# A change to a kernel

A Trainium2 kernel in raw Bass. Each change is traced through the code before it is run; then its result is given, and at the end why.

## The inputs

From the reference program:

~~~python
D_MODEL = 1024
BATCH = 1
SEQ = 512
DEPTH = 1
CTX_LEN = 256
GRID_W = 64
ATTN_HEADS = 8
ATTN_KV_HEADS = 2
ATTN_GROUP = ATTN_HEADS // ATTN_KV_HEADS
HEAD_DIM = 128
ROPE_AXIS_DIM = HEAD_DIM // 2
ROPE_THETA = 10000.0
Q_BLOCK = 128
GDN_HEADS = 8
GDN_DK = 128
GDN_DV = 128
GDN_CHUNK = 64
SHORT_CONV = 3
D_FF = 2816
FFN_CONV = 3
NORM_EPS = 1e-6
ATTN_Q_W = ATTN_HEADS * HEAD_DIM
ATTN_KV_W = ATTN_KV_HEADS * HEAD_DIM
GDN_QK_W = GDN_HEADS * GDN_DK
GDN_V_W = GDN_HEADS * GDN_DV
GDN_CONV_W = 2 * GDN_QK_W + GDN_V_W
IN_SPLITS = (ATTN_KV_W, ATTN_KV_W, GDN_CONV_W, 2 * GDN_HEADS, 2 * GDN_HEADS, ATTN_Q_W, GDN_V_W, 2 * D_MODEL)
CTX_COLS = 2 * ATTN_KV_W + GDN_CONV_W + 4 * GDN_HEADS
IN_COLS = CTX_COLS + ATTN_Q_W + GDN_V_W + 2 * D_MODEL
DEPTH_2 = 2
CHUNK = 64
D_MIX = D_MODEL
POOL_WIDTH = D_MIX // 4
DIFF_WIDTH = D_MIX // 2
GLA_WIDTH = D_MIX // 4
POOL_WINDOWS = (2, 4, 8, 16)
POOL_GROUPS = len(POOL_WINDOWS)
POOL_GDIM = POOL_WIDTH // POOL_GROUPS
EPS = 1e-6
def setup_inputs(seed=0):
    out = dict(first_inputs(seed))
    for name, value in second_inputs(seed + 1).items():
        if name != "x":
            out[name + "_2"] = value
    return out
def setup_inputs(seed=0):
    import zlib
    import numpy as np
    out = dict(_drawn_inputs(seed))
    spreads = {}
    factors = {'q_norm_w': 8.0,
     'k_norm_w': 8.0,
     'gdn_norm_w': 5.855,
     'ffn_conv_b': 4.752,
     'diff_lq2_2': 5.708,
     'gla_b_gate_2': 3.51,
     'gla_norm_g_2': 3.23}
    for name, (base, spread) in spreads.items():
        noise = np.random.default_rng([zlib.crc32(name.encode()), seed]).standard_normal(out[name].shape)
        drawn = base * np.exp(spread * noise) if base else spread * noise
        out[name] = jnp.asarray(drawn.astype(out[name].dtype))
    for name, factor in factors.items():
        out[name] = (out[name] * factor).astype(out[name].dtype)
    return out
~~~

## The kernel

This version passes the check below. Parts that the changes do not touch are left out, as marked.

~~~python
from contextlib import ExitStack, nullcontext
import concourse.bass as bass
import numpy as np
from concourse import mybir
F32 = mybir.dt.float32
F32R = mybir.dt.float32r
ALU = mybir.AluOpType
ACT = mybir.ActivationFunctionType
AX_X = mybir.AxisListType.X
P = 128
D = 1024
KD = D // P
LAT, CTX = 512, 256
TOK = LAT + CTX
TT, TL = TOK // P, LAT // P
EPS = 1e-6
HD = 128
HEADS, KV_HEADS = 8, 2
GROUP = HEADS // KV_HEADS
# ... lines 20 to 40 left out
    at = 0
# ... lines 42 to 50 left out
def _table_columns():
    at = 0
    for name, n in (("ones", P), ("ident", P), ("eps", 1), ("sel", 15), ("le", P), ("ge", P), ("lt", P), ("gt", P),
# ... lines 54 to 62 left out
def shape_tables():
# ... lines 64 to 96 left out
    put("eps", np.full((P, 1), EPS))
# ... lines 98 to 108 left out
    def one(self):
        self.total += 1
        return self.sem, 1
# ... lines 112 to 114 left out
    def at(self, n):
        return self.sem, self.base + n
def build(nc, t_vecs, t_mats, t_tabs, t_rope, t_x, t_w, out):
    with ExitStack() as top:
        signals = {}
        def sig(name):
            if name not in signals:
                signals[name] = Signal(top.enter_context(nc.semaphore(name)))
            return signals[name]
# ... lines 124 to 152 left out
        ps = top.enter_context(nc.psum_tensor("ps", [P, 8, 512], F32))
        def vec(name, i=0, n=1):
            return vecs[:, VEC[name] + i:VEC[name] + i + n]
        def tab(name, i=0, n=P):
            return tabs[:, TAB[name] + i:TAB[name] + i + n]
        ident, ones = tab("ident"), tab("ones")
# ... lines 159 to 164 left out
        first = [t_w["mod_first"][2 * g + half] for p in range(KD // 2) for g in (p, KD // 2 + p) for half in range(2)]
# ... lines 166 to 187 left out
        at = {"issued": 0, "used": 0, "hi": 0, "lo": 0}
# ... lines 189 to 247 left out
        def mod_rows(pe, half, dst):
            w = unit(pe)
            for k in range(4):
                mm = nc.tensor.matmul(dst[32 * k:32 * k + 32, :], cs[:, 4 * half + k, :],
                                      w[:, k * 2 * P:(k + 1) * 2 * P], start=half == 0, stop=half == 1)
            mm.then_inc(*unit_used.one())
        norm_in = [sig(f"norm_in{k}") for k in range(KD)]
        def stage_modulation(x, h, scratch, sq_scratch, spare):
            sq_ok, add_ok, sum_ok, root_ok, rstd_ok = (sig("norm_sq"), sig("o_ss"), sig("norm_sum"), sig("norm_root"),
# ... lines 257 to 259 left out
            sq = [flat[:, i * TOK:(i + 1) * TOK] for i in range(3)]
            acc, r = flat[:, 3 * TOK:4 * TOK], flat[:, 4 * TOK:4 * TOK + TT]
# ... lines 262 to 269 left out
            sums = pair(2)[:, 1024 - TT:1024]
# ... lines 271 to 273 left out
            with stage_block() as block:
# ... lines 275 to 294 left out
                def _(act):
# ... lines 296 to 298 left out
                    def h_high_part(k):
                        for p, (a, b) in enumerate(parts):
                            act.wait_ge(*h_whole.at(2 * k + p + 1))
                            nc.scalar.activation(h[0][:, k, a:b], whole[:, k % 2, a:b], ACT.Identity,
                                                 bias=mod[:, k, p:p + 1]).then_inc(*h_hi.one())
# ... lines 304 to 309 left out
                    for k in range(KD):
# ... lines 311 to 313 left out
                        nc.scalar.activation(sq[k % 3] if k else acc, x[:, k, :], ACT.Square).then_inc(*sq_ok.one())
# ... lines 315 to 317 left out
                    nc.scalar.activation(r, sums, ACT.Sqrt, scale=1.0 / D, bias=tab("eps", 0, 1)).then_inc(*root_ok.one())
# ... lines 319 to 329 left out
                def _(pe):
                    def mod_columns(i):
                        pe.wait_ge(*rows_ok.at(i + 1))
                        for c in range(2):
                            mm = nc.tensor.matmul(bank(i)[:, 2 * P + 2 * c:2 * P + 2 * c + 2],
                                                  rows[:, i, c * P:(c + 1) * P], tab("sel", 0, 2), start=True, stop=True)
# ... lines 336 to 338 left out
                    for i in range(n_groups):
# ... lines 340 to 344 left out
                        for half in range(2):
                            mod_rows(pe, half, bank(i)[:, 0:2 * P])
                        if i in (2, 3):
                            mod_columns(i - 2)
                        if i == 3:
                            pe.wait_ge(*add_ok.at(KD - 1))
                            for t in range(TT):
# ... lines 352 to 355 left out
                            for t in range(TT):
# ... lines 357 to 373 left out
                def _(dve):
                    def bias(p):
# ... lines 376 to 396 left out
                    for k in range(1, KD):
# ... lines 398 to 400 left out
                        nc.vector.tensor_tensor(acc, acc, sq[k % 3], ALU.add).then_inc(*add_ok.one())
                    dve.wait_ge(*root_ok.at(1))
                    nc.vector.reciprocal(r, r).then_inc(*rstd_ok.one())
                    dve.wait_ge(*row_ok.at(1))
                    for k in range(KD):
                        if k % 2 == 0:
                            bias(k // 2)
# ... lines 408 to 422 left out
                    sums_of_squares(pe)
            return mm
        def stage_attn_inputs(h, q, kk, vtok, spare, t1, rope, q_ss):
            evac = sig("gemm_evac")
            rope_in, sq_ok, ss_ok, root_ok = sig("rope_in"), sig("qk_sq"), sig("qk_ss"), sig("qk_root")
            rs_ok, n_ok, rot_ok = sig("qk_rstd"), sig("qk_normed"), sig("qk_rot")
            cos_ok, sin_ok, done = sig("qk_cos"), sig("qk_sin"), sig("qk_done")
# ... lines 430 to 435 stand in the diff
                with stage_block() as block:
                    @block.sync
                    def _(sp):
                        sp.dma_start(rope[:], t_rope).then_inc(*rope_in.dma())
                        stream_weights(sp, 1 + n_items)
                    @block.tensor
                    def _(pe):
                        pe.wait_ge(*sig("tabs_rest").at(0))
                        for a in range(2):
                            w = unit(pe)
                            product_tok(pe, w, h, lambda t: ps[:, 2 + t, 0:KV_HEADS * P], TT, KV_HEADS * P, k0=4 * a,
                                        nk=4, start=a == 0, stop=a == 1).then_inc(*unit_used.one())
                        for n in range(n_items + 2):
# ... lines 449 to 452 left out
                            if 1 <= n <= n_items:
                                i = n - 1
                                pe.wait_ge(*sq_ok.at(i + 1))
                                if 0 < i <= KV_HEADS:
                                    pe.wait_ge(*root_ok.at(i))
                                if i < KV_HEADS:
                                    for a, b in ((0, LAT), (LAT, TOK)):
                                        mm = nc.tensor.matmul(pair(2)[:, a:b], ones, sq[:, i % 2, a:b],
# ... lines 461 to 468 stand in the diff
                                      (n - 2,) if n > 1 else ()):
                                if i >= n_items:
                                    continue
                                if i < KV_HEADS:
                                    pe.wait_ge(*n_ok.at(i + 1))
                                else:
                                    pe.wait_ge(*evac.at(i + 2))
                                if i > 1:
                                    pe.wait_ge(*sin_ok.at(i - 1))
                                nc.tensor.matmul(ps[:, 6 + i % 2, :], tab("rot"), items[i][0][:, 0:LAT],
                                                 start=True, stop=True).then_inc(*rot_ok.one())
                    @block.scalar
                    def _(act):
                        split_hi(act, 0)
                        for n in range(n_items + 1):
                            if n == 1:
# ... lines 485 to 488 left out
                                nc.scalar.copy(vtok, ps[:, 2:2 + TT, 0:KV_HEADS * P]).then_inc(*evac.one())
                            if n < n_items:
# ... lines 491 to 493 left out
                                if n > 1:
                                    act.wait_ge(*ss_ok.at(n - 1))
                                nc.scalar.activation(sq[:, n % 2, 0:m], pair(n % 2)[:, 0:m],
                                                     ACT.Square).then_inc(*sq_ok.one())
                                if n < KV_HEADS:
                                    mm = nc.scalar.copy(src, pair(n % 2)[:, 0:m])
# ... lines 500 to 505 stand in the diff
                                act.wait_ge(*ss_ok.at(i + 1))
# ... lines 507 to 519 stand in the diff
                                i = n - 1
                                src, m, gain = items[i]
                                dve.wait_ge(*root_ok.at(i + 1))
                                nc.vector.reciprocal(root[:, i % 2, 0:m], root[:, i % 2, 0:m]).then_inc(*rs_ok.one())
                                dve.wait_ge(*rs_ok.at(i + 1))
                                nc.vector.scalar_tensor_tensor(out=src, in0=src, scalar=vec(gain),
                                                               in1=root[:, i % 2, 0:m], op0=ALU.mult,
                                                               op1=ALU.mult).then_inc(*n_ok.one())
                            for i in ((n - 2, n - 1) if n - 1 == KV_HEADS else (n - 1,) if n - 1 > KV_HEADS else
                                      (n - 2,) if n > 1 else ()):
                                if i >= n_items:
                                    continue
                                dve.wait_ge(*rot_ok.at(i + 1))
                                if i > 1:
                                    dve.wait_ge(*done.at(i - 1))
# ... lines 535 to 544 stand in the diff
                        for i in range(n_items):
                            x = items[i][0][:, 0:LAT]
                            pool.wait_ge(*rot_ok.at(i + 1))
                            nc.gpsimd.tensor_tensor(x, x, rope[:, 0:LAT], ALU.mult).then_inc(*cos_ok.one())
                            pool.wait_ge(*cos_ok.at(i + 1))
                            pool.wait_ge(*sin_ok.at(i + 1))
                            nc.gpsimd.tensor_tensor(x, x, t1[:, i % 2, :], ALU.add).then_inc(*done.one())
            stage_end()
        def stage_attention(q, kk, vtok, pt, spill, q_scale):
            s_ok, max_ok, nmax_ok, exp_ok, rinv_ok = (sig("score_done"), sig("max_done"), sig("nmax_done"),
                                                      sig("exp_done"), sig("rinv_done"))
            p_ok, t_ok, tev, pv_ok, o_ok = (sig("prob_done"), sig("probT_done"), sig("probT_evac"),
                                            sig("pv_done"), sig("pv_evac"))
            spilled = [sig("attn_spilled0"), sig("attn_spilled1")]
            n_items = HEADS * TL
            rotated, q_made = sig("qk_done"), sig("qk_rstd")
            with ExitStack() as s:
# ... lines 562 to 568 left out
                with stage_block() as block:
                    @block.sync
                    def _(sp):
                        stream_weights(sp, 0)
                        for h in range(HEADS):
# ... lines 574 to 576 left out
                    def _(pe):
                        def scores(i):
                            h, t = divmod(i, TL)
# ... lines 580 to 583 left out
                            if t == 0:
                                pe.wait_ge(*rotated.at(h + 1 - HEADS))
                            for a, b in ((0, LAT), (LAT, TOK)):
                                mm = nc.tensor.matmul(pair(i % 2)[:, a:b], q[:, h, t * P:(t + 1) * P],
                                                      kk[:, h // GROUP, a:b], start=True, stop=True)
# ... lines 589 to 591 left out
                        pe.wait_ge(*sig("qk_root").at(0))
                        pe.wait_ge(*sig("qk_sin").at(0))
                        for i in range(n_items):
                            h, t = divmod(i, TL)
                            if i + 2 < n_items:
                                scores(i + 2)
                            pe.wait_ge(*p_ok.at(i + 1))
                            if i > 0:
                                pe.wait_ge(*tev.at(i))
                            for k in range(TT):
                                mm = nc.tensor.transpose(pt_bank[:, k * P:(k + 1) * P],
# ... lines 603 to 615 stand in the diff
                        def maximum(i):
                            dve.wait_ge(*s_ok.at(i + 1))
                            nc.vector.reduce_max(mx[:, i:i + 1], pair(i % 2)[:, 0:TOK], AX_X).then_inc(*max_ok.one())
                            dve.wait_ge(*max_ok.at(i + 1))
                            nc.vector.tensor_scalar(nmx[:, i:i + 1], mx[:, i:i + 1], q_scale[:, i:i + 1], -1.0,
                                                    ALU.mult, ALU.mult).then_inc(*nmax_ok.one())
# ... lines 622 to 627 stand in the diff
                            dve.wait_ge(*rinv_ok.at(i + 1))
                            nc.vector.tensor_scalar(pr[:, i % 2, :], pr[:, i % 2, :], rinv[:, i:i + 1], None,
                                                    ALU.mult).then_inc(*p_ok.one())
                            if i + 2 < n_items:
                                maximum(i + 2)
                        split_lo(dve, 0)
                    @block.scalar
                    def _(act):
                        def exponentials(i):
# ... lines 637 to 639 left out
                            nc.scalar.activation(pr[:, i % 2, :], pair(i % 2)[:, 0:TOK], ACT.Exp, scale=q_scale[:, i:i + 1],
                                                 bias=nmx[:, i:i + 1],
                                                 accum_out=rsum[:, i:i + 1]).then_inc(*exp_ok.one())
                        exponentials(0)
                        for i in range(n_items):
                            h, t = divmod(i, TL)
# ... lines 646 to 650 left out
                            nc.scalar.copy(pt[:, :, t * P:(t + 1) * P],
                                           pt_bank[:, 0:TOK].rearrange("p (k c) -> p k c", c=P)).then_inc(*tev.one())
# ... lines 653 to 659 left out
        def stage_gdn(h, q, kk, v, beta, log_a, o_tok, spill, small):
            sq_ok, ss_ok, root_ok, rs_ok, scaled = (sig("qk_sq"), sig("qk_ss"), sig("qk_root"),
                                                    sig("qk_rstd"), sig("qk_normed"))
            sq, root = (o_tok[:].rearrange("p t n -> p (t n)")[:, a * 2 * TOK:(a + 1) * 2 * TOK]
# ... lines 664 to 705 left out
            G, STEPS, CS = 4, TT, CTX // P
# ... lines 707 to 719 left out
            def pieces():
                for s in range(PIECES, (STEPS + 1) * PIECES + LAG):
                    for d in range(2):
                        n, k = divmod(s - LAG * d, PIECES)
# ... lines 724 to 729 left out
            with ExitStack() as s:
# ... lines 731 to 813 left out
                with stage_block() as block:
# ... lines 815 to 832 left out
                    def _(pool):
                        def decay_operand(n, g):
                            m = rows(tab("gt" if g < 2 else "lt"))
# ... lines 836 to 918 left out
                    def _(act):
# ... lines 920 to 926 left out
                        def scaled_ks(t, g):
                            act.wait_ge(*pKS.at(n_of(t, g)))
                            for h in range(QUAD):
                                mm = nc.scalar.activation(Bh("X", g)[:, h, :], by_head(own(g))[:, h, :],
                                                          ACT.Copy, scale=one_col(be, t, g, h))
                            mm.then_inc(*aKS.one())
                        def k_decayed(n, g):
# ... lines 934 to 936 left out
                            for h in range(QUAD):
                                mm = nc.scalar.activation(Bh("kd", g)[:, h, :], by_head(own(g))[:, h, :],
                                                          ACT.Copy, scale=one_col(facs(1), n, g, h))
                            mm.then_inc(*aKD.one())
                        def identity(n, d):
# ... lines 942 to 944 left out
                            nc.scalar.copy(by_head(tp[:, d, :], GH), tab("ident32", 0, B32).unsqueeze(1)
# ... lines 946 to 984 left out
                        nc.scalar.activation(gt[:, 2, :], gt[:, 1, :], ACT.Exp, scale=-1.0).then_inc(*ga_ok.one())
                        nc.scalar.activation(gt[:, 5, 0:16], vec("a_log", 0, 16), ACT.Exp).then_inc(*ga_ok.one())
                        act.wait_ge(*ga_ok.at(3))
                        nc.scalar.activation(gt[:, 3, :], gt[:, 2, :], ACT.Ln, bias=1.0).then_inc(*ga_ok.one())
                        for d in range(2):
                            nc.scalar.copy(mask_r[:, d, :], tab("ge" if d else "le")).then_inc(*masks_made.one())
# ... lines 991 to 998 left out
                        for n in range(n_items):
# ... lines 1000 to 1010 left out
                            if 0 <= i < n_unit:
                                act.wait_ge(*ss_ok.at(i + 1))
                                if i > 1:
                                    act.wait_ge(*scaled.at(i - 1))
                                nc.scalar.activation(root[:, i % 2, 0:width(i)], sum_pair(i)[:, 0:width(i)], ACT.Sqrt,
                                                     bias=tab("eps", 0, 1)).then_inc(*root_ok.one())
                            i = n - 1
                            if 0 <= i < n_unit:
                                if i > 1:
                                    act.wait_ge(*ss_ok.at(i - 1))
                                act.wait_ge(*silu_ok.at(i + 1))
                                nc.scalar.activation(sq[:, i % 2, 0:width(i)], dst[i][:, 0:width(i)],
                                                     ACT.Square).then_inc(*sq_ok.one())
                            if n == N_LAST - 1:
                                act.wait_ge(*sums_ok.at(1))
                                nc.scalar.activation(fac[:].rearrange("p a b -> p (a b)"), ps[:, 3, 0:6 * TT * GH],
# ... lines 1027 to 1081 left out
                    def _(dve):
# ... lines 1083 to 1107 left out
                        def masked_scores(n, g):
# ... lines 1109 to 1113 left out
                            nc.vector.tensor_tensor(Bh("Pt", g), by_head(own(g)), rows(tab("le" if g < 2 else "ge")),
# ... lines 1115 to 1121 left out
                        def y_masked(d, name, lev):
                            m = tab(name, lev * B32 // 2, B32 // 2).unsqueeze(1)
# ... lines 1124 to 1139 left out
                        def one_off(n, d):
                            m = tab("one_up" if d else "one_lo", 0, B32 // 2).unsqueeze(1)
# ... lines 1142 to 1211 left out
                        nc.vector.tensor_tensor(gv[0], raw[:, 1], vec("dt_bias", 0, 16).unsqueeze(1)
                                                .to_broadcast([P, TT, 16]), ALU.add).then_inc(*gd_ok.one())
# ... lines 1214 to 1223 left out
                        for d in range(2):
                            nc.vector.scalar_tensor_tensor(
                                out=log_a[:, d], in0=gv[4][:, :, 8 * d:8 * d + 8], scalar=-1.0,
                                in1=gt[:, 5, 8 * d:8 * d + 8].unsqueeze(1).to_broadcast([P, TT, 8]),
                                op0=ALU.mult, op1=ALU.mult).then_inc(*gd_ok.one())
                        for n in range(n_items):
# ... lines 1230 to 1245 left out
                            if 0 <= i < n_unit:
                                x, r = dst[i][:, 0:width(i)], root[:, i % 2, 0:width(i)]
                                dve.wait_ge(*root_ok.at(i + 1))
                                nc.vector.reciprocal(r, r).then_inc(*rs_ok.one())
                                dve.wait_ge(*rs_ok.at(i + 1))
                                nc.vector.scalar_tensor_tensor(out=x, in0=x, scalar=HD ** -0.5 if i < GH else 1.0,
# ... lines 1252 to 1350 left out
                    def _(pe):
# ... lines 1352 to 1458 left out
                        def decay(n, g):
# ... lines 1460 to 1468 left out
                            elif g < 2:
                                pe.wait_ge(*root_ok.at(n_unit))
                            else:
                                pe.wait_ge(*exp_ok.at(1))
                            if n < 2:
                                nc.tensor.matmul(decay_bank(n, g), tab("le" if g < 2 else "ge"), au(n, g),
# ... lines 1475 to 1499 left out
                        def rest_columns(j):
                            for i, g in enumerate(rest_groups(j)):
                                pe.wait_ge(*rows_ok.at(g + 1))
                                for c in range(2):
                                    at_col = P + 4 * i + 2 * c
                                    mm = nc.tensor.matmul(rest_bank(j)[:, at_col:at_col + 2],
                                                          rest_rows[:, g % 2, c * P:(c + 1) * P], tab("sel", 0, 2),
# ... lines 1507 to 1542 left out
                        def decay_sums():
                            pe.wait_ge(*evac.at(n_unit + 1))
                            pe.wait_ge(*gd_ok.at(6))
                            for d in range(2):
                                for i, m in enumerate((tab("le" if d == 0 else "ge"), tab("gt" if d == 0 else "lt"),
# ... lines 1548 to 1576 left out
                        for n in range(n_items):
# ... lines 1578 to 1597 left out
                            if 0 <= i < n_unit:
# ... lines 1599 to 1602 left out
                                else:
                                    pe.wait_ge(*root_ok.at(i))
# ... lines 1605 to 1610 left out
                                mm.then_inc(*ss_ok.one())
# ... lines 1612 to 1684 left out
        def stage_gdn_out(h, o_tok, gdn, attn, y, mats, spill_h, spill_attn):
            z_ok, sq_ok, ss_ok, root_ok = sig("z_silu"), sig("o_sq"), sig("o_ss"), sig("o_root")
            rs_ok, on_ok, tr_ok, done = sig("o_rstd"), sig("o_normed"), sig("o_tr"), sig("gdn_done")
# ... lines 1688 to 1693 left out
            with ExitStack() as s:
                sq = sb(s, "o_sq_buf", TL * GH // 2, P)
# ... lines 1696 to 1698 left out
                with stage_block() as block:
# ... lines 1700 to 1736 left out
                    def _(act):
# ... lines 1738 to 1753 left out
                        act.wait_ge(*ss_ok.at(2))
                        nc.scalar.activation(ss[:], ss[:], ACT.Sqrt, scale=1.0 / HD,
                                             bias=tab("eps", 0, 1)).then_inc(*root_ok.one())
# ... lines 1757 to 1765 left out
                    def _(dve):
# ... lines 1767 to 1773 left out
                        for c in range(2):
                            split_lo(dve, c + 2)
                            half = slice(c * TL * GH // 2, (c + 1) * TL * GH // 2)
                            if c > 0:
                                dve.wait_ge(*ss_ok.at(c))
                            nc.vector.tensor_tensor(sq[:], ov[:, half], ov[:, half], ALU.mult).then_inc(*sq_ok.one())
                            dve.wait_ge(*sq_ok.at(c + 1))
                            nc.vector.reduce_sum(ss[:, half], sq[:], AX_X).then_inc(*ss_ok.one())
                        dve.wait_ge(*root_ok.at(1))
                        nc.vector.reciprocal(ss[:], ss[:]).then_inc(*rs_ok.one())
                        dve.wait_ge(*rs_ok.at(1))
# ... lines 1785 to 1875 left out
        def stage_project(src, x, nk, gain_of=None, load=None, sums=True, split=None, first_gain=None, arrival=None,
# ... lines 1877 to 1886 left out
            with ExitStack() as s:
                xs = src if given else (sbr(s, "src_hi_buf", nk, LAT), sbr(s, "src_lo_buf", nk, LAT))
                sq = sb(s, "project_sq", 2, 2, LAT)
                acc = sb(s, "project_acc", 2, LAT)
                root_first, early = sb(s, "root_first", 1), sig("root_first")
                with stage_block() as block:
# ... lines 1893 to 1946 left out
                    def _(act):
# ... lines 1948 to 1955 left out
                        def squares(n):
                            act.wait_ge(*done.at(n + 1))
                            for i in range(n_sums):
                                if n > 2:
                                    act.wait_ge(*add_ok.at((n - 3) * n_sums + i + 1))
                                nc.scalar.activation(sq[:, i, n % 2, :] if n else acc[:, i, :], x[:, n, :], ACT.Square,
                                                     scale=first_gain(n) if i else 1.0).then_inc(*sq_ok.one())
                        def scaled_part(n):
                            act.wait_ge(*done.at(n + 1))
                            nc.scalar.activation(scaled_to[:, n, :], x[:, n, :], ACT.Copy,
                                                 scale=vec("final2", n)).then_inc(*x_hi.one())
                        def high_part(n):
                            act.wait_ge(*done.at(n + 1))
                            nc.scalar.activation(split[0][0][:, n, :], x[:, n, :], ACT.Copy,
                                                 scale=split[1](n)).then_inc(*x_hi.one())
                        for n in range(KD):
                            if n == 1 and by_token and scaled_to is None:
                                nc.scalar.activation(root_first[:], tab("eps", 0, 1), ACT.Sqrt).then_inc(*early.one())
# ... lines 1974 to 2031 left out
        def stage_up(h, mid, src, scale_of, shift_of, gain2):
# ... lines 2033 to 2035 left out
            sum_ok, root_ok, rstd_ok, row_ok = (sig("norm_sum"), sig("norm_root"), sig("norm_rstd"),
# ... lines 2037 to 2040 left out
            with ExitStack() as s:
# ... lines 2042 to 2046 left out
                with stage_block() as block:
# ... lines 2048 to 2084 left out
                    def _(act):
                        act.wait_ge(*sum_ok.at(0))
                        nc.scalar.activation(root[:], ps[:, 4:8, 0], ACT.Sqrt, scale=1.0 / D,
                                             bias=tab("eps", 0, 1)).then_inc(*root_ok.one())
                        split_hi(act, 1)
                        for k in range(KD):
                            act.wait_ge(*scaled.at(k + 1))
                            nc.scalar.activation(h[0][:, k, :], part[:, k % 3, :], ACT.Identity,
                                                 bias=shift_of(k)).then_inc(*high_ok.one())
# ... lines 2094 to 2112 left out
                    def _(dve):
# ... lines 2114 to 2118 left out
                        dve.wait_ge(*root_ok.at(1))
                        nc.vector.reciprocal(root[:], root[:]).then_inc(*rstd_ok.one())
# ... lines 2121 to 2162 left out
        def root_of_sum(act, bank, dst, root_ok, n_sums):
            act.wait_ge(*sig("norm_sum").at(n_sums))
            nc.scalar.activation(dst, ps[:, bank, :], ACT.Sqrt, scale=1.0 / D,
                                 bias=tab("eps", 0, 1)).then_inc(*root_ok.one())
        def stage_mixer(keep, layer, u, x, first_gain, rstd, mats, mix, sums_of_squares):
# ... lines 2168 to 2177 left out
            scale = 64 ** -0.5
            n_items = DH2 * TL
            evac, tok_evac = sig("gemm_evac"), sig("qk_done")
            root_ok, rs_ok, rt_ok, rc_ok = (sig("norm_root"), sig("norm_rstd"), sig("gate_turned"),
# ... lines 2182 to 2186 left out
            w_ok, prob_ok, t_ok, tev = sig("weight_done"), sig("prob_done"), sig("probT_done"), sig("probT_evac")
# ... lines 2188 to 2219 left out
            with ExitStack() as s:
# ... lines 2221 to 2226 left out
                pt = sb(s, "diff_probsT", 2, LAT)
# ... lines 2228 to 2247 left out
                with stage_block() as block:
# ... lines 2249 to 2252 left out
                    def _(pool):
# ... lines 2254 to 2257 left out
                        for tile in range(2):
                            pool.wait_ge(*scan_ok.at(tile + 1))
                            for half in range(2):
                                w, r = POOL_WINDOWS[2 * tile + half], slice(64 * half, 64 * half + 64)
                                pool.wait_ge(*l_ok.at(2 + 4 * tile + half))
# ... lines 2263 to 2273 left out
                    def _(pe):
# ... lines 2275 to 2344 left out
                        def values(i):
                            h, t = divmod(i, TL)
                            pe.wait_ge(*tev.at(i + 1))
# ... lines 2348 to 2385 left out
                        pe.wait_ge(*rs_ok.at(1))
# ... lines 2387 to 2488 left out
                    def _(act):
# ... lines 2490 to 2493 left out
                        if first_gain is not None:
                            act.wait_ge(*mid_ok.at(n_sums + 2))
                            nc.scalar.activation(rstd[:], second, ACT.Sqrt, scale=1.0 / D,
                                                 bias=tab("eps", 0, 1)).then_inc(*root_ok.one())
# ... lines 2498 to 2509 left out
                        nc.scalar.activation(xg[:, 1, :], xg[:, 1, :], ACT.Exp, scale=-1.0).then_inc(*a_ok.one())
                        act.wait_ge(*a_ok.at(1))
                        nc.scalar.activation(xg[:, 1, :], xg[:, 1, :], ACT.Ln, bias=1.0).then_inc(*a_ok.one())
# ... lines 2513 to 2517 left out
                        for t in (2, 3, 0, 1):
                            nc.scalar.activation(gv[:, t, :], ps[:, 4 + t, 0:256], ACT.Copy,
                                                 scale=columns[:, t:t + 1]).then_inc(*tok_evac.one())
                        act.wait_ge(*d_ok.at(5))
                        nc.scalar.activation(ex[:], bc[:], ACT.Exp, scale=1.0 / 16).then_inc(*a_ok.one())
                        nc.scalar.activation(xg[:, 1, :], bc[:], ACT.Exp, scale=-1.0 / 16).then_inc(*a_ok.one())
                        act.wait_ge(*d_ok.at(6))
                        nc.scalar.activation(xg[:, 2, :], xg[:, 2, :], ACT.Exp, scale=1.0 / 16).then_inc(*a_ok.one())
# ... lines 2526 to 2535 left out
                        for t in range(TL):
                            nc.scalar.activation(dv[:, t, :], ps[:, (2, 3, 6, 7)[t], :], ACT.Copy,
                                                 scale=columns[:, t:t + 1]).then_inc(*tok_evac.one())
# ... lines 2539 to 2550 left out
                        def exponentials(i):
# ... lines 2552 to 2554 left out
                            else:
                                act.wait_ge(*rs_ok.at(1))
                            n = (i % TL + 1) * P
                            for m in range(2):
                                nc.scalar.activation(pr[:, i % 2, m, 0:n], score(i, m), ACT.Exp, scale=scale,
                                                     bias=nmx[:, i, m:m + 1],
                                                     accum_out=rsum[:, i, m:m + 1]).then_inc(*exp_ok.one())
                        def probs_evac(i):
# ... lines 2563 to 2566 left out
                            nc.scalar.copy(pt[:, i % 2, 0:n], ps[:, 2, 0:n]).then_inc(*tev.one())
                        def values_evac(i):
# ... lines 2569 to 2572 left out
                            nc.scalar.activation(o[:, h % 2, t, :], ps[:, 3, t * P:(t + 1) * P], ACT.Copy,
                                                 scale=rinv[:, i, 0:1]).then_inc(*o_ok.one())
# ... lines 2575 to 2577 left out
                        def root_of_head(h):
                            act.wait_ge(*sq_ok.at(TL * (h + 1)))
                            nc.scalar.activation(oss[:, TL * h:TL * h + TL], oss[:, TL * h:TL * h + TL], ACT.Sqrt,
                                                 bias=tab("eps", 0, 1)).then_inc(*hroot_ok.one())
# ... lines 2582 to 2584 left out
                        for s in range(SLOTS):
# ... lines 2586 to 2589 left out
                            if s == 0:
                                act.wait_ge(*d_ok.at(22))
                                nc.scalar.activation(gss[:], gss[:], ACT.Sqrt, scale=1.0 / 64,
                                                     bias=tab("eps", 0, 1)).then_inc(*a_ok.one())
# ... lines 2594 to 2603 left out
                            if s in (1, 6):
                                act.wait_ge(*back_ok.at(BACK_OF_POOL[s // 6]))
                                nc.scalar.activation(mix[:, s // 6, :], ps[:, 2, :], ACT.Copy,
                                                     scale=vec("pool_scale", 2 * layer + s // 6)).then_inc(*back_evac.one())
                            elif s in (2, 4):
                                p = (s - 2) // 2
                                act.wait_ge(*back_ok.at(BACK_OF_GLA[p]))
                                nc.scalar.activation(mix[:, 6 + p, :], ps[:, 2, :], ACT.Copy,
                                                     scale=vec("gla_norm", 2 * layer + p)).then_inc(*back_evac.one())
                            elif s > 1:
                                h = (s - 3) // 2
                                act.wait_ge(*back_ok.at(BACK_OF_HEAD[h]))
                                nc.scalar.activation(mix[:, 2 + h, :], ps[:, 2, :], ACT.Copy,
                                                     scale=gain[:, h:h + 1]).then_inc(*back_evac.one())
# ... lines 2618 to 2640 left out
                        nc.scalar.activation(xs[0][:, 5, :], ps[:, 2, :], ACT.Copy,
                                             scale=gain[:, 3:4]).then_inc(*src_hi.one())
                    @block.vector
                    def _(dve):
# ... lines 2645 to 2649 left out
                        dve.wait_ge(*root_ok.at(1))
                        if first_gain is None:
                            nc.vector.reciprocal(rstd[:], rstd[:]).then_inc(*rs_ok.one())
                        else:
                            nc.vector.reciprocal(first, first).then_inc(*mid_ok.one())
# ... lines 2655 to 2659 left out
                            dve.wait_ge(*root_ok.at(2))
                            nc.vector.reciprocal(rstd[:], rstd[:]).then_inc(*x_ok.one())
                            dve.wait_ge(*x_ok.at(2))
                            nc.vector.tensor_tensor(rstd[:], rstd[:], first, ALU.mult).then_inc(*rs_ok.one())
                        dve.wait_ge(*rs_ok.at(1))
# ... lines 2665 to 2765 left out
                        def probabilities(i):
                            n = (i % TL + 1) * P
                            dve.wait_ge(*exp_ok.at(2 * i + 2))
                            nc.vector.reciprocal(rinv[:, i, :], rsum[:, i, :]).then_inc(*rinv_ok.one())
# ... lines 2770 to 2777 left out
                        def head_scaled(h):
                            dve.wait_ge(*hroot_ok.at(h + 1))
                            r = oss[:, TL * h:TL * h + TL]
                            nc.vector.reciprocal(r, r).then_inc(*hrs_ok.one())
# ... lines 2782 to 2789 left out
                        for s in range(SLOTS):
# ... lines 2791 to 2798 left out
                            if starting:
                                maximum(starting[0])
                                if s == 0:
                                    dve.wait_ge(*a_ok.at(11))
                                    nc.vector.reciprocal(gss[:], gss[:]).then_inc(*d_ok.one())
# ... lines 2804 to 2832 left out
        def stage_mlp1(z, mid, n_tiles, rstd, sums_of_squares=None):
# ... lines 2834 to 2836 left out
            with ExitStack() as s:
                r = sb(s, "relu", 2, LAT)
                r2 = sb(s, "relu_sq", 2, LAT)
                with stage_block() as block:
# ... lines 2841 to 2863 left out
                    def _(dve):
                        split_lo(dve, 1)
                        if fresh:
                            dve.wait_ge(*root_ok.at(1))
                            nc.vector.reciprocal(rstd[:], rstd[:]).then_inc(*rs_ok.one())
                            dve.wait_ge(*rs_ok.at(1))
# ... lines 2870 to 2883 left out
        def stage_final(y, store):
# ... lines 2885 to 2888 left out
            with ExitStack() as s:
                r = sb(s, "final_rstd", TL)
                row = sb(s, "final_row", LAT)
                with stage_block() as block:
# ... lines 2893 to 2903 left out
                    def _(act):
                        act.wait_ge(*sum_ok.at(0))
                        nc.scalar.activation(r[:], ps[:, 4:8, 0], ACT.Sqrt, scale=1.0 / D,
                                             bias=tab("eps", 0, 1)).then_inc(*root_ok.one())
# ... lines 2908 to 2910 left out
                    def _(pe):
                        pe.wait_ge(*rs_ok.at(1))
# ... lines 2913 to 2918 left out
                    def _(dve):
                        dve.wait_ge(*root_ok.at(1))
                        nc.vector.reciprocal(r[:], r[:]).then_inc(*rs_ok.one())
# ... lines 2922 to 3026 left out
    def put(name, a, at=0):
# ... lines 3028 to 3083 left out
        for s, half in enumerate("ab"):
# ... lines 3085 to 3111 left out
~~~

## The check

Each version is built for the chip and then run in the instruction-level simulator with its race detector on. The run must end, and the outputs must be finite and agree with the reference within bounds. A version can fail by a data race, a semaphore race, a deadlock, NaN or inf, wrong values, a read of memory that it has not written, or a refusal by the build. The simulator fills memory that was never written with NaN and refuses most reads of bytes that still belong to an earlier tile.

## Change 1, to the kernel above

~~~diff
--- before.py
+++ after.py
@@ -430,6 +430,7 @@
             items = [(kk[:, i, :], TOK, "k_norm") for i in range(KV_HEADS)] + \
                     [(q[:, i, :], LAT, "q_norm") for i in range(HEADS)]
             n_items = len(items)
+            first_half = HEADS // 2 * TL
             with ExitStack() as s:
                 sq, root = (spare[:].rearrange("p t n -> p (t n)")[:, a * 2 * TOK:(a + 1) * 2 * TOK]
                             .rearrange("p (b n) -> p b n", b=2) for a in range(2))
@@ -461,8 +462,8 @@
                                                               start=True, stop=True)
                                 else:
                                     for t in range(TL):
-                                        c = (i - KV_HEADS) * TL + t
-                                        mm = nc.tensor.matmul(ps[:, 4, c:c + 1], sq[:, i % 2, t * P:(t + 1) * P],
+                                        half, c = divmod((i - KV_HEADS) * TL + t, first_half)
+                                        mm = nc.tensor.matmul(ps[:, 4 + half, c:c + 1], sq[:, i % 2, t * P:(t + 1) * P],
                                                               ones[:, 0:1], start=True, stop=True)
                                 mm.then_inc(*ss_ok.one())
                             for i in ((n - 2, n - 1) if n - 1 == KV_HEADS else (n - 1,) if n - 1 > KV_HEADS else
@@ -500,6 +501,10 @@
                                 else:
                                     mm = nc.scalar.activation(src, pair(n % 2)[:, 0:m], ACT.Copy, scale=vec("q_norm"))
                                 mm.then_inc(*evac.one())
+                            if n == n_items - 1:
+                                act.wait_ge(*ss_ok.at(KV_HEADS + HEADS // 2))
+                                nc.scalar.activation(q_ss[:, 0:first_half], ps[:, 4, 0:first_half], ACT.Sqrt,
+                                                     scale=1.0 / HD, bias=tab("eps", 0, 1)).then_inc(*root_ok.one())
                             if 0 < n <= KV_HEADS:
                                 i = n - 1
                                 m = items[i][1]
@@ -507,13 +512,19 @@
                                 nc.scalar.activation(root[:, i % 2, 0:m], pair(2)[:, 0:m], ACT.Sqrt,
                                                      scale=1.0 / HD, bias=tab("eps", 0, 1)).then_inc(*root_ok.one())
                         act.wait_ge(*ss_ok.at(n_items))
-                        nc.scalar.activation(q_ss, ps[:, 4, 0:HEADS * TL], ACT.Sqrt, scale=1.0 / HD,
-                                             bias=tab("eps", 0, 1)).then_inc(*root_ok.one())
+                        nc.scalar.activation(q_ss[:, first_half:], ps[:, 5, 0:first_half], ACT.Sqrt,
+                                             scale=1.0 / HD, bias=tab("eps", 0, 1)).then_inc(*root_ok.one())
                     @block.vector
                     def _(dve):
                         for j in range(3):
                             split_lo(dve, j)
                         for n in range(n_items + 2):
+                            if n == n_items:
+                                scale = q_ss[:, 0:first_half]
+                                dve.wait_ge(*root_ok.at(KV_HEADS + 1))
+                                nc.vector.reciprocal(scale, scale).then_inc(*rs_ok.one())
+                                dve.wait_ge(*rs_ok.at(KV_HEADS + 1))
+                                nc.vector.tensor_scalar(scale, scale, HD ** -0.5, None, ALU.mult).then_inc(*rs_ok.one())
                             if n < n_items:
                                 split_lo(dve, n + 3)
                             if 1 <= n <= KV_HEADS:
@@ -535,10 +546,6 @@
                                 dve.wait_ge(*rope_in.at(16))
                                 nc.vector.tensor_tensor(t1[:, i % 2, :], ps[:, 6 + i % 2, :], rope[:, LAT:],
                                                         ALU.mult).then_inc(*sin_ok.one())
-                        dve.wait_ge(*root_ok.at(KV_HEADS + 1))
-                        nc.vector.reciprocal(q_ss, q_ss).then_inc(*rs_ok.one())
-                        dve.wait_ge(*rs_ok.at(KV_HEADS + 1))
-                        nc.vector.tensor_scalar(q_ss, q_ss, HD ** -0.5, None, ALU.mult).then_inc(*rs_ok.one())
                     @block.gpsimd
                     def _(pool):
                         pool.wait_ge(*rope_in.at(16))
@@ -603,13 +610,14 @@
                                                          pr[:, i % 2, k * P:(k + 1) * P], ident)
                             mm.then_inc(*t_ok.one())
                             if t == TL - 1:
-                                pe.wait_ge(*tev.at(i + 1))
+                                c = (h // GROUP) * P
                                 if h > 0:
                                     pe.wait_ge(*o_ok.at(h))
-                                for k in range(TT):
-                                    c = (h // GROUP) * P
-                                    mm = nc.tensor.matmul(ps[:, 6, :], vtok[:, k, c:c + P],
-                                                          pt[:, k, :], start=k == 0, stop=k == TT - 1)
+                                for n, a, b in ((i, 0, t * P), (i + 1, t * P, LAT)):
+                                    pe.wait_ge(*tev.at(n))
+                                    for k in range(TT):
+                                        mm = nc.tensor.matmul(ps[:, 6, a:b], vtok[:, k, c:c + P], pt[:, k, a:b],
+                                                              start=k == 0, stop=k == TT - 1)
                                 mm.then_inc(*pv_ok.one())
                     @block.vector
                     def _(dve):
@@ -622,6 +630,12 @@
                         dve.wait_ge(*q_made.at(0))
                         maximum(0)
                         maximum(1)
+                        scale = q_scale[:, n_items // 2:]
+                        dve.wait_ge(*sig("qk_root").at(0))
+                        nc.vector.reciprocal(scale, scale).then_inc(*q_made.one())
+                        dve.wait_ge(*q_made.at(1))
+                        nc.vector.tensor_scalar(scale, scale, HD ** -0.5, None, ALU.mult).then_inc(*q_made.one())
+                        dve.wait_ge(*q_made.at(2))
                         for i in range(n_items):
                             dve.wait_ge(*exp_ok.at(i + 1))
                             nc.vector.reciprocal(rinv[:, i:i + 1], rsum[:, i:i + 1]).then_inc(*rinv_ok.one())
~~~

### Trace

1. The hunks in order, without judgement:
   - a: adds `first_half = HEADS // 2 * TL` = 16.
   - b: PE sums of q squares go to `ps[:, 4 + half, c]`, banks 4 and 5, columns 0..15, instead of bank 4, columns 0..31.
   - c: ACT at n = 9 takes a Sqrt of bank 4 into `q_ss[:, 0:16]`; it increments `qk_root`.
   - d: the final ACT Sqrt reads bank 5 into `q_ss[:, 16:]`. DVE at n = 10 does the reciprocal and HD**-0.5 for columns 0..15, with two `qk_rstd` increments.
   - e: the DVE tail over all of `q_ss` is removed.
   - f: attention PV into bank 6 is split into columns 0:384 after `tev.at(i)` and 384:512 after `tev.at(i+1)`; the `o_ok` wait moves ahead.
   - g: attention DVE finishes `q_scale[:, 16:]` after `maximum(1)`, with two `qk_rstd` increments.

2. Indices of b. n_items = 10, KV_HEADS = 2, TL = 4. Item 2 gives 0..3, half 0. Item 5 gives 12..15, half 0. Item 6 gives 16..19, so half 1, c 0..3. Item 9 gives 28..31, half 1, c 12..15. Each Sqrt therefore reads 16 written columns of its bank. Placed at 0:16 and 16:32 of `q_ss`, they keep the old order head * TL + t.

3. Do these writes meet the k-head sums in `pair(2)`? Those sums span 768 columns, so banks 4 and 5. Item 2 waits `root_ok.at(2)`, which follows ACT's last `pair(2)` read. Item 6 comes later on the same PE stream, so bank 5 is covered too. Every one-column matmul has start and stop set. Its first_mm clears bits of the bank and leaves data alone, as the Trainium skill's PSUM page states, so earlier columns survive.

4. Does ACT's read of bank 4 at n = 9 collide with PE? It waits `ss_ok.at(KV_HEADS + HEADS // 2)` = at(6), i.e. items 0..5 complete, the last writers of bank 4. Items 6..9 write bank 5, the projections use `pair(n % 2)`, banks 0..3, and rotations use 6 and 7. No other bank 4 access is printed in this interval. The same ACT trip has already waited `ss_ok.at(n - 1)` = 8, so this wait adds no block.

5. `qk_root` counts: n = 1 gives 1, n = 2 gives 2, n = 9 gives 3, the tail gives 4. ACT is the only incrementer, and its queue is FIFO. DVE at n = 10 waits `root_ok.at(KV_HEADS + 1)` = 3, exactly the first-half Sqrt. PE waits use only 1 and 2. In attention `sig("qk_root").at(0)` is the whole previous total, 4, because `stage_end()` follows the stage. That base meaning agrees with `rotated.at(h + 1 - HEADS)`: h = 0 gives 10 - 7 = 3, item 2, the first q head.

6. Can DVE's earlier wait form a cycle? At n = 10 DVE has issued every `split_lo(dve, n + 3)` for n = 0..9 and the rotated products through item 8. ACT's increment 3 needs PE's projection 9 and ss 8. PE's n = 9 rotation is item 8 and needs `sin_ok.at(7)`, item 6, already issued by DVE at n = 7. Nothing at PE n = 9 needs DVE's n = 10 trip. The internal waits of `unit` are left out, but DVE's split work precedes the new wait in full.

7. `qk_rstd` counts: k heads give 1 and 2, the reciprocal 3, `tensor_scalar` 4. The in-place read is guarded by `rs_ok.at(KV_HEADS + 1)` = 3. The stage total remains 4, so `q_made.at(0)` in attention still covers the scaled first half. Attention then adds 5 and 6. `q_made.at(1)` = 5 guards the second reciprocal's result, and `q_made.at(2)` = 6 guards the scaled values. DVE makes all of them. The lines that end the attention stage are left out; the increments go through `one()`, which keeps the running total.

8. The removed tail carried a wait that implied all sums were done. Does attention DVE now start too early? `maximum(0)` waits `s_ok.at(1)`, a PE increment after all PE sums; matmuls complete in program order. It reads banks 0,1 and `q_scale[:, 0:1]`, ready by step 7. ACT's final Sqrt may still run, reading bank 5 and writing columns 16..31. Both bank and bytes differ. `maximum(1)` uses banks 2,3 and column 1. PE's transposes come only after `pe.wait_ge(*sig("qk_root").at(0))`, so bank 5 is not overwritten under that Sqrt.

9. Is the second half ready at its first reader? The first is `maximum(16)`, issued on trip i = 14. The g block precedes trip 0: it waits `qk_root` = 4, takes the reciprocal, waits 5, scales, waits 6. ACT's `exponentials(16)` takes both `scale=q_scale[:, 16:17]` and `bias=nmx[:, 16:17]`. Its wait lines (637..639) are left out. The bias already needs `nmax_ok`, whose increment comes after DVE's wait for 6. ACT reads of columns 0..15 are disjoint from g's writes. `n_items // 2` = 32 // 2 = 16 equals `first_half`.

10. Could the g block hang? It needs ACT's tail Sqrt, hence ss 10, hence PE at n = 10 of the earlier stage. None of these waits for attention work, and DVE is still free to serve item 0 afterwards.

11. PV in f, h = 0: i = 3, t = 3, ranges (3, 0, 384) and (4, 384, 512). `tev.at(3)` means items 0..2 evacuated, which wrote pt columns 0:384. `tev.at(4)` covers 384:512. Middle, h = 4: i = 19, waits 19 and 20. Last, h = 7: i = 31, waits 31 and 32, the final evacuation. The ranges cover 512 columns without a gap.

12. Does the second group's start damage the first? The first group has run k = 0..5 and is complete; the clear touches bits, not data. The second overwrites columns 384:512 at k = 0 and accumulates k = 1..5, its own bits set by k = 0. No two groups are open together.

13. New overlap: PE reads `pt[:, k, 0:384]` while ACT writes `pt[:, :, 384:512]`. Within each k row of 512 the elements are disjoint. ACT also reads `pt_bank` while PE writes bank 6. `pt_bank`'s definition is left out, but it needs 768 contiguous columns and the transposes never wait for `o_ok`, so bank 6 cannot belong to it; banks 0..3 hold scores. That leaves 4 and 5, different banks.

14. Moving `o_ok.at(h)` before `tev.at(i + 1)`: no PE increment lies between the two waits, and `t_ok` for item i is already attached to the transposes. ACT can thus evacuate in either order. Bank 6 is guarded before its first write. `pv_ok` sits on the last matmul of the second group, after both groups, so the next head's pt overwrite and the bank 6 evacuation see everything. One increment per head remains.

15. Operands: Sqrt reads fp32 PSUM with the `eps` column as bias; DVE in-place work is on SBUF; each matmul output stays in one bank. `n`, `half` and `scale` shadow nothing read later in the printed functions. No space grows.

16. No fault was found. The riskiest new access is PV's read of pt columns 0:384 beside ACT's strided write of 384:512, closed by `pe.wait_ge(*tev.at(n))` with n = i for that range. Second is the deferred scale, closed by `dve.wait_ge(*q_made.at(2))`. The residual doubt lies in the omitted waits. The forecast is that the version passes.

Verdict before the run: it passes the check (chance of passing: 89 in 100).

### Result

The version passed the check. It also gave the right result on a Trainium2 chip.

## Why change 1 passed

A near version failed with a data race:

~~~text
PsumBankConflict: PSUM bank conflict (core 0): Activation READ(ps) and the earlier PE WRITE(ps) both use PSUM bank 4, partitions 0-31, and nothing orders them: the earlier instruction is PE instruction #564 and engine Activation is only synchronized with PE instructions through #560.
Prior Instruction I-957 :  PE Matmult out=[dt.float32@ps_set+2075:[[4096, 128], [1, 1]]] in=[dt.float32@tabs_set:[[3152, 128], [1, 1]], dt.float32@o_tok_set+384:[[4096, 128], [1, 128]]] start_tensor_calc=True stop_tensor_calc=True tile_size=(128, 128) tile_position=(0, 0)  update:S[qk_ss]++1
[cut]
~~~

From that version to this one:

~~~diff
--- before.py
+++ after.py
@@ -463,6 +463,6 @@
                                 else:
                                     for t in range(TL):
-                                        c = (i - KV_HEADS) * TL + t
-                                        mm = nc.tensor.matmul(ps[:, 4, c:c + 1], sq[:, i % 2, t * P:(t + 1) * P],
+                                        half, c = divmod((i - KV_HEADS) * TL + t, first_half)
+                                        mm = nc.tensor.matmul(ps[:, 4 + half, c:c + 1], sq[:, i % 2, t * P:(t + 1) * P],
                                                               ones[:, 0:1], start=True, stop=True)
                                 mm.then_inc(*ss_ok.one())
@@ -513,5 +513,5 @@
                                                      scale=1.0 / HD, bias=tab("eps", 0, 1)).then_inc(*root_ok.one())
                         act.wait_ge(*ss_ok.at(n_items))
-                        nc.scalar.activation(q_ss[:, first_half:], ps[:, 4, first_half:HEADS * TL], ACT.Sqrt,
+                        nc.scalar.activation(q_ss[:, first_half:], ps[:, 5, 0:first_half], ACT.Sqrt,
                                              scale=1.0 / HD, bias=tab("eps", 0, 1)).then_inc(*root_ok.one())
                     @block.vector
~~~

The easiest place to break is ACT's new Sqrt at n = 9. It reads `ps[:, 4, 0:first_half]` while PE may still be summing later heads. The trip has waited `ss_ok.at(n - 1)`, value 8, and `act.wait_ge(*ss_ok.at(KV_HEADS + HEADS // 2))`, value 6. Neither covers items 8 and 9.

What keeps it right is `half, c = divmod((i - KV_HEADS) * TL + t, first_half)` with `ps[:, 4 + half, c:c + 1]`. Items 2 to 5 fill bank 4, and items 6 to 9 go to bank 5, where their sums are read only after `ss_ok.at(n_items)`.

The near version left every sum in bank 4. Its message names an offset of 2075 = 4 * 512 + 27, so column 27: item 8, t = 3, the matmul that increments `qk_ss`. ACT was synchronized only through #560, and the write is #564. The reader is likely the early Sqrt, since the last one waits for all ten items. Its columns 0..15 do not overlap column 27, yet the bank is shared.

The message states the rule for two engines in one bank. The Trainium skill's PSUM page says the same of a bank and 32-partition quadrant, even at disjoint columns, and reports `PSUM_COLLISION` on the chip. The near version on a chip is not run.

The trace in hindsight. The forecast was right. Step 4 decided it: after ss 6 nothing more enters bank 4, because "Items 6..9 write bank 5". The near version's message confirms that this split carries the change. Step 13 inferred the banks of `pt_bank` from its size and the printed waits. Step 9 for `exponentials`, step 14 for the pt overwrite and bank 6 evacuation, and step 6 for `unit` rested partly on left-out lines. The pass settles those doubts for the simulator, and the correct chip result agrees.

To carry over. When a read of PSUM results is moved ahead of later matmuls of the same series, list every matmul its wait does not cover and check that none writes the bank and 32-partition quadrant being read, even at other columns, unless it is ordered after the read.
